# A change to a kernel

A Trainium2 kernel in Tile for eight cores. Each change is traced through the code before it is run; then its result is given, and at the end why.

## The inputs

From the reference program:

~~~python
D_MODEL = 1024
BATCH = 1
SEQ = 512
DEPTH = 1
A_HEADS = 16
A_HEAD_DIM = 64
A_WIDTH = A_HEADS * A_HEAD_DIM
DILATED_PATTERNS = ((128, 1), (512, 4), (2048, 16))
N_BUCKETS = 32
MAX_EXACT = N_BUCKETS // 2
MAX_DISTANCE = 2048
M_HEADS = 4
M_WIDTH = 2 * D_MODEL
M_HEAD_DIM = M_WIDTH // M_HEADS
CONV_K = 4
QKV_BLOCK = 4
CHUNK = 64
EPS = 1e-6
N_IN = 4 * A_WIDTH + 3 * M_WIDTH + 2 * D_MODEL
SPLIT_POINTS = (A_WIDTH, 2 * A_WIDTH, 3 * A_WIDTH, 4 * A_WIDTH, 4 * A_WIDTH + M_WIDTH, 4 * A_WIDTH + 2 * M_WIDTH, 4 * A_WIDTH + 3 * M_WIDTH)
kernel_name = 'hybrid_dilated_attn_mlstm_gated'
_first_inputs = setup_float32
_narrow_inputs = setup_float32
~~~

The reference program's inputs, by name, type and shape, before any split over the cores:

~~~text
x: bfloat16 [1, 512, 1024]
norm_in_g: bfloat16 [1, 1024]
w_in: bfloat16 [1, 1024, 12288]
gate_b: bfloat16 [1, 2048]
conv_w: bfloat16 [1, 4, 2048]
conv_b: bfloat16 [1, 2048]
wq_m: bfloat16 [1, 512, 4, 4]
wk_m: bfloat16 [1, 512, 4, 4]
wv_m: bfloat16 [1, 512, 4, 4]
w_if: bfloat16 [1, 6144, 8]
b_if: bfloat16 [1, 8]
head_norm_g: bfloat16 [1, 2048]
skip_m: bfloat16 [1, 2048]
w_pa: bfloat16 [1, 1024, 1024]
w_pb: bfloat16 [1, 2048, 1024]
w_out: bfloat16 [1, 1024, 1024]
rel_bias: bfloat16 [32, 16]
norm_out_g: bfloat16 [1024]
~~~

## The kernel

This version passes the check below. Parts that the changes do not touch are left out, as marked.

~~~python
import math
import numpy as np
import ml_dtypes
from concourse import mybir
import concourse.bass as bass
from concourse.libnrt import PhysicalAddress, get_dma_mask_from_physical, logical_to_physical_core_id
BF = mybir.dt.bfloat16
F32 = mybir.dt.float32
ACTF = mybir.ActivationFunctionType
ALU = mybir.AluOpType
AX = mybir.AxisListType
GROUPS = [list(range(8))]
EPS = 1e-6
HD = ("core_a", "core_b")
ALL = ("core_a", "core_b", "hbm")
SET_LN = "natural_log_exp_and_others"
def input_shard_spec():
    return {
        "conv_w": (None, None, HD),
        "conv_b": (None, HD),
        "head_norm_g": (None, HD),
        "skip_m": (None, HD),
        "wq_m": (None, HD, None, None),
        "wk_m": (None, HD, None, None),
        "wv_m": (None, HD, None, None),
        "gate_b": (None, ALL),
    }
def _bucket(d):
    if d < 16:
        return d
    v = np.float32(np.log(np.float32(d) / np.float32(16.0)))
    v = np.float32(np.float32(v / np.float32(math.log(2048 / 16))) * np.float32(16.0))
    return min(16 + int(v), 31)
def _consts():
    bf = ml_dtypes.bfloat16
    oh = np.zeros((34, 640), np.float32)
# ... lines 37 to 44 left out
        oh[_bucket(d), x] = 1.0
        logn[x] = math.log(n)
    hi = logn.astype(bf).astype(np.float32)
    oh[32] = hi
    oh[33] = np.where(logn < -1e29, 0.0, logn - hi)
    oh = oh[:, ::-1].copy()
    p = np.arange(128)
    ident = np.eye(128, dtype=np.float32)
    mask4 = (p[:, None] // 4 == p[None, :] // 4).astype(np.float32)
    im = np.concatenate([ident, mask4, np.ones((128, 128)), ident[::-1], (p[:, None] % 4 == np.arange(4)[None, :])], 1)
# ... lines 55 to 59 left out
        perm = np.zeros((64, 64), np.float32)
# ... lines 61 to 70 left out
        perm[36, 26] = 1
        perm[37, 27] = 1
# ... lines 73 to 77 left out
def kernel(tc, ins, outs):
    nc = tc.nc
    oh_n, im_n, pc_n = _consts()
    oh_d = nc.inline_tensor(oh_n, name="c_onehot")
    im_d = nc.inline_tensor(im_n, name="c_im")
    pc_d = nc.inline_tensor(pc_n, name="c_pc")
    bt_d = nc.dram_tensor("bias_row", [2, 640], F32)
    x_in = ins["x"]
    wv_ = ins["w_in"][0].rearrange("(k p) n -> p k n", p=128)
    with tc.sbuf_pool(name="sb", bufs=1) as sb, tc.sbuf_pool(name="wk", bufs=2) as wk, \
            tc.psum_pool(name="ps", bufs=7) as psp, tc.psum_pool(name="pa", bufs=1) as pap, \
            tc.manual_schedule():
        def ps(shape=(128, 512), dt=F32, name="psb"):
            return psp.tile(list(shape), dt, name=name, tag="ps")
        xs = sb.tile([128, 4, 1024], BF, name="xs")
        xv = x_in[0].rearrange("(a p) d -> p a d", p=128)
        im = sb.tile([128, 516], BF, name="im")
        sv = sb.tile([38, 128], BF, name="sv")
# ... lines 96 to 101 left out
        mask4 = im[:, 128:256]
        ones = im[:, 256:384]
        aident = im[:, 384:512]
        pid_g = nc.gpsimd.partition_id()
# ... lines 106 to 109 left out
        pc = sb.tile([128, 384], BF, name="pc")
        nc.gpsimd.dma_start(out=pc[:], in_=pc_d[bass.ds(pid_g * 128, 128), :])
        cmask = pc[:, 0:64]
        perm = pc[0:38, 64:92]
        sel = pc[0:64, 128:384]
        w_a = sb.tile([128, 8, 768], BF, name="w_a", tag="big_a")
        w_xm = w_a[:, :, 0:256]
        w_at = w_a[:, :, 256:768].rearrange("p k (i n) -> p k i n", i=4)
        w_g = sb.tile([128, 8, 256], BF, name="w_g")
# ... lines 119 to 124 left out
        compc = sb.tile([128, 3, 6, 4], BF, name="compc")
        wifc = sb.tile([128, 6, 8], BF, name="wifc")
# ... lines 127 to 130 left out
        w_oz = sb.tile([128, 2, 8, 512], BF, name="w_oz", tag="big_oz")
        w_o = w_oz[:, 0]
# ... lines 133 to 136 left out
        bifc = sb.tile([128, 8], BF, name="bifc")
        nc.gpsimd.dma_start(out=bifc[:], in_=ins["b_if"][0].partition_broadcast(128))
        oh = sb.tile([34, 640], BF, name="oh")
        nc.gpsimd.dma_start(out=oh[:], in_=oh_d[:, :])
        rb = sb.tile([34, 2], BF, name="rb")
        nc.gpsimd.memset(rb[32:34, :], 1.0)
        nc.gpsimd.dma_start(out=rb[0:32, :], in_=ins["rel_bias"][:, bass.ds(pid_g * 2, 2)])
# ... lines 144 to 146 left out
        xmr = sb.tile([128, 2, 516], BF, name="xmr")
        xcr = sb.tile([128, 2, 512], BF, name="xcr")
        gall = sb.tile([64, 2, 512], BF, name="gall")
        gr = sb.tile([128, 8, 2, 64], BF, name="gr")
        yar = sb.tile([128, 8, 64], BF, name="yar")
        ymr = sb.tile([128, 8, 4, 32], BF, name="ymr")
        fall = sb.tile([128, 8, 512], BF, name="fall")
        def pair_send(cc, sem, dst, src):
            for arm in tc.SwitchCoreId([mybir.EngineType.Pool], n=128):
                me = int(arm) % 128
                to = logical_to_physical_core_id(arm.logical ^ 1, arm.node_id_4, trn_type="TRN2")
                pa_ = PhysicalAddress.from_phys(to, node_id=arm.node_id_4)
                mask = get_dma_mask_from_physical(me, to)
                assert mask == 0xFFFF
                cc.remote_dma(dst, src, remote_sem=sem, pid=pa_.pnc, routing_id=pa_.rid, dma_engine_mask=mask)
            cc.wait_inc(sem, 16, acquire=[dst])
        flat = lambda t: t[:].rearrange("p a f -> p (a f)")
        pid_v = nc.vector.partition_id()
        h_v = pid_v % 2
        hd_v = pid_v // 2
        eps_t = sb.tile([128, 1], F32, name="eps_t")
        nc.vector.memset(eps_t[:], EPS)
        one1 = sb.tile([1, 1], F32, name="one1")
        nc.vector.memset(one1[:], 1.0)
        xm = sb.tile([128, 2, 516], BF, name="xm")
        nc.vector.memset(xm[:, :, 0:4], 0.0)
        zr = sb.tile([128, 512], F32, name="zr")
        nc.vector.memset(zr[:], 0.0)
        kz = sb.tile([128, 2, 512], BF, name="kz")
        vz = sb.tile([128, 2, 4, 128], BF, name="vz")
        nc.vector.memset(kz[:], 0.0)
        with tc.collective(replica_groups=GROUPS, shared_outs=[xmr[:], xcr[:], gall[:], gr[:], yar[:], ymr[:], fall[:]], sems=7) as cc:
            sm = cc.sems
            wu = ps()
            for _ in range(9):
                nc.tensor.matmul(wu[:], lhsT=kz[:, 0, 0:128], rhs=kz[:, 0, :], start=True, stop=True)
            ss = sb.tile([128, 4], F32, name="ss")
            rx = sb.tile([128, 4], F32, name="rx")
            dr = sb.tile([128, 4, 128], BF, name="dr")
            svt = sb.tile([128, 28], F32, name="svt")
            def rms_tile(t):
                junk = wk.tile([128, 1024], BF, name="junk")
                if t % 2 == 0:
                    nc.vector.tensor_tensor_reduce(out=junk[:], in0=xs[:, t, :], in1=xs[:, t, :], scale=1.0, scalar=0.0, op0=ALU.mult, op1=ALU.add, accum_out=ss[:, t:t + 1])
                else:
                    nc.scalar.activation(out=junk[:], in_=xs[:, t, :], func=ACTF.Square, accum_out=ss[:, t:t + 1])
            def rms_pair(t):
                nc.scalar.activation(out=rx[:, t:t + 2], in_=ss[:, t:t + 2], func=ACTF.Ln, scale=1.0 / 1024, bias=eps_t[:])
                nc.scalar.activation(out=rx[:, t:t + 2], in_=rx[:, t:t + 2], func=ACTF.Exp, scale=-0.5)
            def rms_diag(t):
                for q in (t, t + 1):
                    nc.vector.tensor_scalar(out=dr[:, q, :], in0=ident, scalar1=rx[:, q:q + 1], scalar2=None, op0=ALU.mult)
            def xt_mm(p, k, ts):
                for t in ts:
                    nc.tensor.matmul(p[:, 128 * t:128 * t + 128], lhsT=xs[:, t, 128 * k:128 * k + 128], rhs=dr[:, t, :], start=True, stop=True)
# ... lines 202 to 212 left out
            nc.vector.memset(vz[:], 0.0)
            gin = lambda k: svt[:, k:k + 1]
            cw = lambda tap, c: svt[:, 8 + 2 * tap + c:9 + 2 * tap + c]
            cb = lambda c: svt[:, 16 + c:17 + c]
            hng = lambda c: svt[:, 18 + c:19 + c]
            skp = lambda c: svt[:, 22 + c:23 + c]
            xT = sb.tile([128, 8, 512], BF, name="xT")
            xTo = sb.tile([128, 8, 256], BF, name="xTo", tag="xTo")
            def xt_evac(p, k):
                if k % 2 == 0:
                    nc.vector.tensor_scalar(out=xT[:, k, :], in0=p[:], scalar1=gin(k), scalar2=None, op0=ALU.mult)
                else:
                    nc.scalar.activation(out=xT[:, k, :], in_=p[:], func=ACTF.Copy, scale=gin(k))
# ... lines 226 to 231 left out
            pxm = [ps(name="xmp") for _ in range(2)]
            xm_mm = lambda c, k: nc.tensor.matmul(pxm[c][:], lhsT=w_xm[:, k, 128 * c:128 * c + 128], rhs=xT[:, k, :], start=(k == 0), stop=(k == 7))
            for k in range(5, 8):
                p = ps(name="xtp")
# ... lines 236 to 241 left out
            nc.scalar.preload_act_table(ACTF.Silu)
            nc.scalar.activation(out=xm[:, 0, 4:516], in_=pxm[0][:], func=ACTF.Copy)
            for k in range(8):
                nc.vector.tensor_copy(xTo[:, k, :], xT[:, k, bass.ds(h_v, 256, step=2)])
            for k in range(8):
                xm_mm(1, k)
            svq = ps([128, 28], name="svq")
            nc.tensor.matmul(svq[:], lhsT=sv[:], rhs=perm, start=True, stop=True)
            nc.vector.tensor_copy(xm[:, 1, 4:516], pxm[1][:])
            nc.vector.tensor_copy(svt[:, 8:28], svq[:, 8:28])
            pair_send(cc, sm[0], flat(xmr), flat(xm))
            cdg = sb.tile([128, 2, 4, 128], BF, name="cdg", tag="cdg")
            for c in range(2):
                for tap in range(4):
                    nc.vector.tensor_scalar(out=cdg[:, c, tap, :], in0=ident, scalar1=cw(tap, c), scalar2=None, op0=ALU.mult)
            tho = sb.tile([128, 4, 256], BF, name="tho")
            szm = sb.tile([128, 4, 256], BF, name="szm")
            def own_proj(w, dst, fn, sc, c2):
                p = ps()
                for c in range(2):
                    for k in range(8):
                        nc.tensor.matmul(p[:, 256 * c:256 * c + 256], lhsT=w[:, k, 128 * (2 * c2 + c):128 * (2 * c2 + c) + 128], rhs=xTo[:, k, :], start=(k == 0), stop=(k == 7))
                nc.scalar.activation(out=dst[:, 2 * c2:2 * c2 + 2, :], in_=p[:].rearrange("p (a b) -> p a b", a=2), func=fn, scale=sc)
            own_proj(w_o, tho, ACTF.Tanh, 0.5, 0)
            comp = sb.tile([128, 3, 4, 4], BF, name="comp")
            nc.vector.tensor_copy(compc[:, :, 4:6, :], compc[:, :, 0:2, :])
            nc.vector.tensor_copy(comp[:], compc[:, :, bass.ds(h_v * 2, 4), :])
            wexp = sb.tile([128, 6, 4, 8], BF, name="wexp")
            nc.vector.tensor_tensor(out=wexp[:], in0=wifc[:].unsqueeze(2).to_broadcast([128, 6, 4, 8]), in1=im[:, 512:516].unsqueeze(1).unsqueeze(3).to_broadcast([128, 6, 4, 8]), op=ALU.mult)
            bd = sb.tile([128, 3, 4, 32, 4], BF, name="bd")
            for i in (1, 0, 2):
                for c in range(4):
                    nc.gpsimd.tensor_tensor(out=bd[:, i, c], in0=mask4.rearrange("p (g o) -> p g o", o=4), in1=comp[:, i, c].unsqueeze(1).to_broadcast([128, 32, 4]), op=ALU.mult)
            bdm = lambda i, c: bd[:, i, c].rearrange("p g o -> p (g o)")
            xc = sb.tile([128, 2, 512], BF, name="xc")
            for c in range(2):
                p = ps()
                for tap in range(4):
                    nc.tensor.matmul(p[:], lhsT=cdg[:, c, tap, :], rhs=xm[:, c, 1 + tap:513 + tap], start=(tap == 0), stop=(tap == 3))
                nc.scalar.activation(out=xc[:, c, :], in_=p[:], func=ACTF.Silu, bias=cb(c))
            wep = ps([128, 192], name="wep")
            nc.tensor.matmul(wep[:], lhsT=mask4, rhs=wexp[:].rearrange("p a o n -> p (a o n)"), start=True, stop=True)
            wtmp = sb.tile([128, 3, 8, 8], F32, name="wtmp")
            for i in range(3):
                nc.vector.tensor_tensor(out=wtmp[:, i], in0=wep[:, 64 * i:64 * i + 64].rearrange("p (q n) -> p q n", n=8), in1=comp[:, i, 0:2].rearrange("p c o -> p (c o)").unsqueeze(2).to_broadcast([128, 8, 8]), op=ALU.mult)
            wpr = sb.tile([128, 3, 2, 8], F32, name="wpr")
            nc.vector.tensor_reduce(out=wpr[:].rearrange("p i c n -> p (i c) n"), in_=wtmp[:].rearrange("p i (c o) n -> p (i c) n o", c=2), axis=AX.X, op=ALU.add)
            wgc = sb.tile([128, 2, 2, 8], BF, name="wgc")
            nc.vector.tensor_tensor(out=wgc[:, 0], in0=wpr[:, 0], in1=wpr[:, 1], op=ALU.add)
            nc.vector.tensor_copy(wgc[:, 1], wpr[:, 2])
            own_proj(w_o, tho, ACTF.Tanh, 0.5, 1)
            pair_send(cc, sm[1], flat(xcr), flat(xc))
            gp = ps([8, 512], name="gp")
            for c in range(2):
# ... lines 296 to 298 left out
            gl = sb.tile([8, 2, 512], BF, name="gl")
            nc.vector.tensor_copy(gl[:, 0, :], gp[:])
            gl_last = nc.vector.tensor_tensor(out=gl[:, 1, :], in0=gp[:], in1=gl[:, 0, :], op=ALU.subtract)
            inc = cc.remote_dma_broadcast_einops(flat(gall), flat(gl), remote_sem=sm[2], repeat="R p f -> S (R p) f")
            cc.wait_inc(sm[2], inc, acquire=[gall[:]])
            w_pa = sb.tile([128, 8, 1024], BF, name="w_pa")
            w_pb0 = sb.tile([128, 8, 1024], BF, name="w_pb0")
            w_pb1 = sb.tile([128, 8, 1024], BF, name="w_pb1", tag="big_oz")
# ... lines 307 to 309 left out
            for i in range(4):
                d_ = nc.sync.dma_start(out=w_pb0[:, 2 * i:2 * i + 2, :], in_=wpbv[:, 2 * i:2 * i + 2, :])
                if i == 0:
                    tc.add_manual_dep(d_.ins, gl_last.ins.name, mybir.DependencyInfo(mybir.DependencyClass.Sync, mybir.DependencyReason.DATA), reason="stream after the gate exchange")
            for i in range(4):
                nc.sync.dma_start(out=w_pb1[:, 2 * i:2 * i + 2, :], in_=wpbv[:, 8 + 2 * i:10 + 2 * i, :])
            xt = sb.tile([128, 512], BF, name="xt")
            gout = sb.tile([128, 512], BF, name="gout")
# ... lines 318 to 320 left out
            w_out = sb.tile([128, 8, 1024], BF, name="w_out", tag="big_a")
            for half in range(2):
                for h in range(2):
                    nc.sync.dma_start(out=xt[64 * half + 32 * h:64 * half + 32 * h + 32, :], in_=xtok[h, :, 512 * half:512 * half + 512])
                nc.sync.dma_start(out=gout[64 * half:64 * half + 64, :], in_=ins["norm_out_g"][512 * half:512 * half + 512].partition_broadcast(64))
            own_proj(w_z, szm, ACTF.Silu, 1.0, 0)
            bp0 = ps([2, 512], name="bp0")
            nc.tensor.matmul(bp0[:], lhsT=rb[:], rhs=oh[:, 0:512], start=True, stop=True)
            bp1 = ps([2, 128], name="bp1")
            nc.tensor.matmul(bp1[:], lhsT=rb[:], rhs=oh[:, 512:640], start=True, stop=True)
            brow = sb.tile([2, 640], F32, name="brow", tag="dd")
            nc.vector.tensor_copy(brow[:, 0:512], bp0[:])
            nc.vector.tensor_copy(brow[:, 512:640], bp1[:])
            nc.gpsimd.dma_start(out=bt_d[:, :], in_=brow[:])
            own_proj(w_z, szm, ACTF.Silu, 1.0, 1)
            nc.scalar.preload_act_table_set(SET_LN)
            biff = sb.tile([128, 2], F32, name="biff")
            nc.vector.tensor_copy(biff[:], bifc[:, bass.ds(hd_v, 2, step=4)])
            gbh = sb.tile([128, 2], F32, name="gbh")
            nc.vector.tensor_scalar(out=gbh[:], in0=svt[:, 26:28], scalar1=0.5, scalar2=None, op0=ALU.mult)
            xco = sb.tile([128, 4, 256], BF, name="xco")
            nc.vector.tensor_copy(xco[:, 0:2, :], xc[:, :, bass.ds(h_v, 256, step=2)])
            nc.vector.tensor_copy(xco[:, 2:4, :], xcr[:, :, bass.ds(h_v, 256, step=2)])
            pairm = sb.tile([128, 128], F32, name="pairm")
            for i in range(2):
                nc.vector.tensor_tensor(out=pairm[:, 64 * i:64 * i + 64], in0=ident[:, 0:64], in1=ident[:, 64:128], op=ALU.add)
            mb = sb.tile([128, 2, 512], F32, name="mb")
            bta = bt_d[:, :]
            nc.gpsimd.dma_start(out=mb[:], in_=bass.AP(bta.tensor, 1, [[1, 128], [640, 2], [1, 512]]))
# ... lines 350 to 354 left out
            lx = sb.tile([128, 512], F32, name="lx", tag="t_a")
            nc.scalar.activation(out=lx[:], in_=pf[:], func=ACTF.Abs, bias=biff[:, 1:2])
            mn = sb.tile([128, 512], F32, name="mn", tag="t_b")
# ... lines 358 to 360 left out
            kT = sb.tile([128, 4, 512], BF, name="kT")
            qTm = sb.tile([128, 4, 256], BF, name="qTm")
            vm = sb.tile([128, 4, 512], BF, name="vm")
# ... lines 364 to 372 left out
            Fc = sb.tile([128, 512], F32, name="Fc")
            nc.vector.tensor_tensor_scan(out=Fc[:], data0=mn[:], data1=lx[:], initial=0.0, op0=ALU.add, op1=ALU.subtract)
            av = sb.tile([128, 512], F32, name="av")
            nc.vector.scalar_tensor_tensor(out=av[:], in0=pi[:], scalar=biff[:, 0:1], in1=Fc[:], op0=ALU.add, op1=ALU.subtract)
            Mc = sb.tile([128, 512], F32, name="Mc")
# ... lines 378 to 383 left out
            for t in range(4):
# ... lines 385 to 387 left out
                nc.scalar.activation(out=vm[:, t, :], in_=p[:], func=ACTF.Copy)
            def rev(a):
                b = a.rearrange("p (a b) -> p a b", b=128)
                d = [list(z) for z in b.ap]
                return bass.AP(b.tensor, b.offset + 127 * d[2][0], [d[0], d[1], [-d[2][0], 128]])
# ... lines 393 to 398 left out
            ac = sb.tile([128, 4], F32, name="ac")
            nc.vector.tensor_copy(ac[:], acp[:])
            Mo = sb.tile([128, 256], F32, name="Mo")
            nc.vector.tensor_copy(Mo[:], Mc[:, bass.ds(h_v, 256, step=2)])
            off = [0, 256, 448, 576]
            dd = sb.tile([128, 640], F32, name="dd", tag="dd")
# ... lines 405 to 407 left out
            ee = sb.tile([128, 640], BF, name="ee")
            nc.scalar.activation(out=ee[:], in_=dd[:], func=ACTF.Exp, scale=-1.0)
            em2 = sb.tile([128, 256], F32, name="em2")
# ... lines 411 to 416 left out
            qT = sb.tile([128, 512], BF, name="qT")
# ... lines 418 to 428 left out
            pt = sb.tile([128, 640], BF, name="pt")
# ... lines 430 to 435 left out
            pz = ps(name="pz")
# ... lines 437 to 440 left out
            yT = pap.tile([128, 512], F32, name="yT", tag="yT")
            def att(ti):
                nk = 128 * (ti + 1)
                sc = []
                for a in range(2):
                    p = ps()
                    nc.tensor.matmul(p[:, 0:nk], lhsT=qT[:, 128 * ti:128 * ti + 128], rhs=kz[:, a, 0:nk], start=True, stop=True)
                    sbt = wk.tile([128, 512], F32, name="sbt")
                    mx = wk.tile([128, 4], F32, name="mx", bufs=4)
                    nc.vector.tensor_tensor_reduce(out=sbt[:, 0:nk], in0=p[:, 0:nk], in1=mb[:, a, 384 - 128 * ti:512], scale=-1.0, scalar=3.0e38, op0=ALU.add, op1=ALU.min, accum_out=mx[:, 0:1])
                    pe = wk.tile([128, 512], BF, name="pe", bufs=4)
                    nc.scalar.activation(out=pe[:, 0:nk], in_=sbt[:, 0:nk], func=ACTF.Exp, scale=-1.0, bias=mx[:, 0:1], accum_out=mx[:, 1:2])
                    sc.append((pe, mx))
                return sc
            def att2(ti, sc):
                nk = 128 * (ti + 1)
                for a in range(2):
                    pe, mx = sc[a]
                    nc.vector.reciprocal(mx[:, 2:3], mx[:, 1:2])
                    dg = wk.tile([128, 128], BF, name="dg")
                    nc.vector.tensor_scalar(out=dg[:], in0=aident, scalar1=mx[:, 2:3], scalar2=0.5, op0=ALU.mult, op1=ALU.mult)
                    p2 = ps()
                    for st in range(ti + 1):
                        nc.tensor.matmul(p2[:, 128 * st:128 * st + 128], lhsT=pe[:, 128 * st:128 * st + 128], rhs=dg[:], start=True, stop=True)
                    ptt = wk.tile([128, 512], BF, name="ptt")
                    nc.scalar.activation(out=ptt[:, 0:nk], in_=p2[:, 0:nk], func=ACTF.Copy)
                    sc[a] = ptt
            def att3(ti, sc):
                for a in range(2):
                    for st in range(ti + 1):
                        nc.tensor.matmul(yT[:, 128 * ti:128 * ti + 128], lhsT=vz[:, a, st, :], rhs=sc[a][:, 128 * st:128 * st + 128], start=(a == 0 and st == 0), stop=(a == 1 and st == ti))
            s0 = att(0)
            ab = sb.tile([128, 4, 256], BF, name="ab")
            bb = sb.tile([128, 4, 256], BF, name="bb")
# ... lines 475 to 478 left out
            d2 = sb.tile([128, 256], F32, name="d2")
            nc.scalar.activation(out=d2[:], in_=dn[:], func=ACTF.Square)
            uu = sb.tile([128, 2, 4, 256], BF, name="uu", tag="xTo")
# ... lines 482 to 490 left out
            for c in range(4):
                nc.vector.tensor_scalar(out=ab[:, c, :], in0=szm[:, c, :], scalar1=hng(c), scalar2=None, op0=ALU.mult)
                nc.vector.tensor_scalar(out=bb[:, c, :], in0=xco[:, c, :], scalar1=skp(c), scalar2=None, op0=ALU.mult)
            nc.gpsimd.tensor_tensor(out=bb[:], in0=bb[:], in1=szm[:], op=ALU.mult)
            pg = [ps(name="pg") for _ in range(2)]
            def g_mm(c):
                for k in range(8):
                    nc.tensor.matmul(pg[c][:], lhsT=w_g[:, k, 128 * c:128 * c + 128], rhs=xT[:, k, :], start=(k == 0), stop=(k == 7))
# ... lines 499 to 502 left out
            mu = sb.tile([128, 256], F32, name="mu")
            mub = sb.tile([128, 256], BF, name="mub")
            va = sb.tile([128, 256], F32, name="va")
            rsd = sb.tile([128, 256], BF, name="rsd")
            ysd = sb.tile([128, 8, 4, 32], BF, name="ysd")
            w1 = sb.tile([128, 4, 256], BF, name="w1", tag="cdg")
# ... lines 509 to 512 left out
            nc.vector.tensor_scalar(out=va[:], in0=va[:], scalar1=2.0 ** -60, scalar2=2.0 ** 60, op0=ALU.max, op1=ALU.min)
            nc.scalar.activation(out=va[:], in_=va[:], func=ACTF.Ln)
            nc.scalar.activation(out=rsd[:], in_=va[:], func=ACTF.Exp, scale=-0.5)
# ... lines 516 to 520 left out
            inc = cc.remote_dma_broadcast_einops(ymr[:].rearrange("p r c t -> p r (c t)"), ysd[:].rearrange("p r c t -> p r (c t)"), remote_sem=sm[5], rearrange="R p S f -> S p R f")
            cc.wait_inc(sm[5], inc, acquire=[ymr[:]])
            g_mm(0)
            s1 = att(1)
            att2(0, s0)
            s2 = att(2)
            att3(0, s0)
            att2(1, s1)
            g_mm(1)
# ... lines 530 to 532 left out
            att3(2, s2)
            att2(3, s3)
            att3(3, s3)
            nc.scalar.preload_act_table(ACTF.Tanh)
            thz = sb.tile([128, 512], BF, name="thz")
            sz = sb.tile([128, 512], BF, name="sz")
            nc.scalar.activation(out=thz[:], in_=pz[:], func=ACTF.Tanh, scale=0.5)
            nc.vector.scalar_tensor_tensor(out=sz[:], in0=thz[:], scalar=1.0, in1=pz[:], op0=ALU.add, op1=ALU.mult)
            ysa = sb.tile([128, 8, 64], BF, name="ysa")
            for h in range(2):
                nc.vector.tensor_tensor(out=ysa[:, :, 32 * h:32 * h + 32], in0=yT[:].rearrange("p (s i h) -> p h s i", s=8, h=2)[:, h], in1=sz[:].rearrange("p (s i h) -> p h s i", s=8, h=2)[:, h], op=ALU.mult)
            inc = cc.remote_dma_broadcast_einops(yar[:], ysa[:], remote_sem=sm[4], rearrange="R p S f -> S p R f")
            cc.wait_inc(sm[4], inc, acquire=[yar[:]])
            gsd = sb.tile([128, 8, 2, 64], BF, name="gsd")
            for c in range(2):
                for h in range(2):
                    nc.scalar.activation(out=gsd[:, :, c, 32 * h:32 * h + 32], in_=pg[c][:].rearrange("p (s i h) -> p h s i", s=8, h=2)[:, h], func=ACTF.Tanh, scale=0.5, bias=gbh[:, c:c + 1])
            inc = cc.remote_dma_broadcast_einops(gr[:].rearrange("p r c t -> p r (c t)"), gsd[:].rearrange("p r c t -> p r (c t)"), remote_sem=sm[3], rearrange="R p S f -> S p R f")
            cc.wait_inc(sm[3], inc, acquire=[gr[:]])
            nc.scalar.preload_act_table_set(SET_LN)
            grv = gr[:].rearrange("p r c t -> p (r c) t")
            pm = pap.tile([128, 512], F32, name="pm", tag="yT")
# ... lines 555 to 561 left out
            mg2 = sb.tile([128, 8, 64], F32, name="mg2", tag="t_a")
# ... lines 563 to 567 left out
            mg1 = sb.tile([128, 8, 64], F32, name="mg1", tag="t_b")
            mg = sb.tile([128, 8, 64], BF, name="mg")
# ... lines 570 to 577 left out
            hh = sb.tile([128, 512], F32, name="hh", tag="t_c")
            nc.vector.scalar_tensor_tensor(out=hh[:], in0=po[:], scalar=0.5, in1=xt[:], op0=ALU.mult, op1=ALU.add)
            hj = sb.tile([128, 512], BF, name="hj")
            so = sb.tile([128, 1], F32, name="so")
            nc.scalar.activation(out=hj[:], in_=hh[:], func=ACTF.Square, accum_out=so[:])
            pso = ps([128, 1], name="pso")
            nc.tensor.matmul(pso[:], lhsT=pairm[:], rhs=so[:], start=True, stop=True)
            ro = sb.tile([128, 2], F32, name="ro")
            nc.scalar.activation(out=ro[:, 0:1], in_=pso[:], func=ACTF.Ln, scale=1.0 / 1024, bias=eps_t[:])
            nc.scalar.activation(out=ro[:, 1:2], in_=ro[:, 0:1], func=ACTF.Exp, scale=-0.5)
            fin = sb.tile([128, 512], BF, name="fin")
            nc.vector.scalar_tensor_tensor(out=fin[:], in0=hh[:], scalar=ro[:, 1:2], in1=gout[:], op0=ALU.mult, op1=ALU.mult)
            inc = cc.remote_dma_broadcast_einops(fall[:], fin[:], remote_sem=sm[6], repeat="R p f -> S p R f")
            cc.wait_inc(sm[6], inc, acquire=[fall[:]])
# ... lines 592 to 597 left out
~~~

## The check

Each version is built for the chip and then run in the instruction-level simulator with its race detector on. The run must end, and the outputs must be finite and agree with the reference within bounds. A version can fail by a data race, a semaphore race, a deadlock, NaN or inf, wrong values, a read of memory that it has not written, or a refusal by the build. The simulator fills memory that was never written with NaN and refuses most reads of bytes that still belong to an earlier tile. Tile gives a tile its slot at its first write; tiles of one tag take their slots in the order in which the code first writes them, while other ready work may be reordered; a deadlock over slots is found when the kernel is built. The race detector takes semaphore waits and drains, with what follows from them, as order. Queue order serves between TensorE's matmuls and transposes, except in the row-tile case below; on another engine it does not order a compute instruction's write after an earlier compute instruction's read, whatever the distance. It also counts as data races, when nothing orders them, two engines on one PSUM bank and 32-partition quadrant, reads included; two matmuls from different row tiles of one tiling mode into one bank and quadrant; and two Pool instructions in which different Q7 cores both read or both write the same 16 partitions, the cores being counted from each operand's start partition. A wait on an engine's compute instruction covers its earlier compute instructions. Most reads of SBUF or PSUM bytes last written under another tensor's name are refused, padding included.

## Change 1, to the kernel above

~~~diff
--- before.py
+++ after.py
@@ -107,6 +107,11 @@
         pid_s = nc.sync.partition_id()
         hd_s = pid_s // 2
         oth_s = hd_s * 4 + 1 - pid_s
+        oh = sb.tile([34, 640], BF, name="oh")
+        nc.gpsimd.dma_start(out=oh[:], in_=oh_d[:, :])
+        rb = sb.tile([34, 2], BF, name="rb")
+        nc.gpsimd.memset(rb[32:34, :], 1.0)
+        nc.gpsimd.dma_start(out=rb[0:32, :], in_=ins["rel_bias"][:, bass.ds(pid_g * 2, 2)])
         pc = sb.tile([128, 384], BF, name="pc")
         nc.gpsimd.dma_start(out=pc[:], in_=pc_d[bass.ds(pid_g * 128, 128), :])
         cmask = pc[:, 0:64]
@@ -136,11 +141,6 @@
             nc.sync.dma_start(out=w_oz[:, a, :, 256:512], in_=wv_[:, :, bass.ds(oth_s * 256 + base, 256)])
         bifc = sb.tile([128, 8], BF, name="bifc")
         nc.gpsimd.dma_start(out=bifc[:], in_=ins["b_if"][0].partition_broadcast(128))
-        oh = sb.tile([34, 640], BF, name="oh")
-        nc.gpsimd.dma_start(out=oh[:], in_=oh_d[:, :])
-        rb = sb.tile([34, 2], BF, name="rb")
-        nc.gpsimd.memset(rb[32:34, :], 1.0)
-        nc.gpsimd.dma_start(out=rb[0:32, :], in_=ins["rel_bias"][:, bass.ds(pid_g * 2, 2)])
         for i in (1, 0, 2, 3):
             nc.sync.dma_start(out=w_at[:, :, i, :], in_=wv_[:, :, bass.ds(pid_s * 128 + 1024 * i, 128)])
         nc.sync.dma_start(out=w_g[:], in_=wv_[:, :, bass.ds(pid_s * 256 + 10240, 256)])
@@ -166,26 +166,32 @@
         hd_v = pid_v // 2
         eps_t = sb.tile([128, 1], F32, name="eps_t")
         nc.vector.memset(eps_t[:], EPS)
+        mhalf = sb.tile([128, 1], F32, name="mhalf")
+        nc.vector.memset(mhalf[:], -0.5)
         one1 = sb.tile([1, 1], F32, name="one1")
         nc.vector.memset(one1[:], 1.0)
         xm = sb.tile([128, 2, 516], BF, name="xm")
         nc.vector.memset(xm[:, :, 0:4], 0.0)
         zr = sb.tile([128, 512], F32, name="zr")
-        nc.vector.memset(zr[:], 0.0)
         kz = sb.tile([128, 2, 512], BF, name="kz")
         vz = sb.tile([128, 2, 4, 128], BF, name="vz")
-        nc.vector.memset(kz[:], 0.0)
+        wz = sb.tile([128, 512], BF, name="wz")
+        nc.vector.memset(wz[:], 0.0)
+        nc.vector.memset(fall[:], 0.0)
+        nc.gpsimd.memset(kz[:], 0.0)
+        nc.gpsimd.memset(vz[:], 0.0)
+        nc.gpsimd.memset(zr[:], 0.0)
         with tc.collective(replica_groups=GROUPS, shared_outs=[xmr[:], xcr[:], gall[:], gr[:], yar[:], ymr[:], fall[:]], sems=7) as cc:
             sm = cc.sems
             wu = ps()
             for _ in range(9):
-                nc.tensor.matmul(wu[:], lhsT=kz[:, 0, 0:128], rhs=kz[:, 0, :], start=True, stop=True)
+                nc.tensor.matmul(wu[:], lhsT=wz[:, 0:128], rhs=wz[:], start=True, stop=True)
             ss = sb.tile([128, 4], F32, name="ss")
             rx = sb.tile([128, 4], F32, name="rx")
             dr = sb.tile([128, 4, 128], BF, name="dr")
             svt = sb.tile([128, 28], F32, name="svt")
             def rms_tile(t):
-                junk = wk.tile([128, 1024], BF, name="junk")
+                junk = wk.tile([128, 1024], BF, name="junk", tag="sbt")
                 if t % 2 == 0:
                     nc.vector.tensor_tensor_reduce(out=junk[:], in0=xs[:, t, :], in1=xs[:, t, :], scale=1.0, scalar=0.0, op0=ALU.mult, op1=ALU.add, accum_out=ss[:, t:t + 1])
                 else:
@@ -210,7 +216,6 @@
             nc.vector.tensor_copy(svt[:, 0:8], svp[:, 0:8])
             rms_diag(0)
             rms_diag(2)
-            nc.vector.memset(vz[:], 0.0)
             gin = lambda k: svt[:, k:k + 1]
             cw = lambda tap, c: svt[:, 8 + 2 * tap + c:9 + 2 * tap + c]
             cb = lambda c: svt[:, 16 + c:17 + c]
@@ -229,6 +234,8 @@
             for k in range(5):
                 xt_mm(pk[k], k, (2, 3))
                 xt_evac(pk[k], k)
+            svq = ps([128, 28], name="svq")
+            nc.tensor.matmul(svq[:], lhsT=sv[:], rhs=perm, start=True, stop=True)
             pxm = [ps(name="xmp") for _ in range(2)]
             xm_mm = lambda c, k: nc.tensor.matmul(pxm[c][:], lhsT=w_xm[:, k, 128 * c:128 * c + 128], rhs=xT[:, k, :], start=(k == 0), stop=(k == 7))
             for k in range(5, 8):
@@ -241,19 +248,48 @@
             xm_mm(0, 7)
             nc.scalar.preload_act_table(ACTF.Silu)
             nc.scalar.activation(out=xm[:, 0, 4:516], in_=pxm[0][:], func=ACTF.Copy)
+            nc.vector.tensor_copy(svt[:, 8:28], svq[:, 8:28])
             for k in range(8):
                 nc.vector.tensor_copy(xTo[:, k, :], xT[:, k, bass.ds(h_v, 256, step=2)])
             for k in range(8):
                 xm_mm(1, k)
-            svq = ps([128, 28], name="svq")
-            nc.tensor.matmul(svq[:], lhsT=sv[:], rhs=perm, start=True, stop=True)
-            nc.vector.tensor_copy(xm[:, 1, 4:516], pxm[1][:])
-            nc.vector.tensor_copy(svt[:, 8:28], svq[:, 8:28])
-            pair_send(cc, sm[0], flat(xmr), flat(xm))
             cdg = sb.tile([128, 2, 4, 128], BF, name="cdg", tag="cdg")
             for c in range(2):
                 for tap in range(4):
                     nc.vector.tensor_scalar(out=cdg[:, c, tap, :], in0=ident, scalar1=cw(tap, c), scalar2=None, op0=ALU.mult)
+            nc.vector.tensor_copy(xm[:, 1, 4:516], pxm[1][:])
+            bp0 = ps([2, 512], name="bp0")
+            nc.tensor.matmul(bp0[:], lhsT=rb[:], rhs=oh[:, 0:512], start=True, stop=True)
+            bp1 = ps([2, 128], name="bp1")
+            nc.tensor.matmul(bp1[:], lhsT=rb[:], rhs=oh[:, 512:640], start=True, stop=True)
+            pair_send(cc, sm[0], flat(xmr), flat(xm))
+            comp = sb.tile([128, 3, 4, 4], BF, name="comp")
+            nc.vector.tensor_copy(compc[:, :, 4:6, :], compc[:, :, 0:2, :])
+            nc.vector.tensor_copy(comp[:], compc[:, :, bass.ds(h_v * 2, 4), :])
+            wexp = sb.tile([128, 6, 4, 8], BF, name="wexp")
+            nc.vector.tensor_tensor(out=wexp[:], in0=wifc[:].unsqueeze(2).to_broadcast([128, 6, 4, 8]), in1=im[:, 512:516].unsqueeze(1).unsqueeze(3).to_broadcast([128, 6, 4, 8]), op=ALU.mult)
+            wep = ps([128, 192], name="wep")
+            nc.tensor.matmul(wep[:], lhsT=mask4, rhs=wexp[:].rearrange("p a o n -> p (a o n)"), start=True, stop=True)
+            brow = sb.tile([2, 640], F32, name="brow", tag="dd")
+            nc.vector.tensor_copy(brow[:, 0:512], bp0[:])
+            nc.vector.tensor_copy(brow[:, 512:640], bp1[:])
+            nc.gpsimd.dma_start(out=bt_d[:, :], in_=brow[:])
+            wtmp = sb.tile([128, 3, 8, 8], F32, name="wtmp")
+            for i in range(3):
+                nc.vector.tensor_tensor(out=wtmp[:, i], in0=wep[:, 64 * i:64 * i + 64].rearrange("p (q n) -> p q n", n=8), in1=comp[:, i, 0:2].rearrange("p c o -> p (c o)").unsqueeze(2).to_broadcast([128, 8, 8]), op=ALU.mult)
+            wpr = sb.tile([128, 3, 2, 8], F32, name="wpr")
+            nc.vector.tensor_reduce(out=wpr[:].rearrange("p i c n -> p (i c) n"), in_=wtmp[:].rearrange("p i (c o) n -> p (i c) n o", c=2), axis=AX.X, op=ALU.add)
+            wgc = sb.tile([128, 2, 2, 8], BF, name="wgc")
+            nc.vector.tensor_tensor(out=wgc[:, 0], in0=wpr[:, 0], in1=wpr[:, 1], op=ALU.add)
+            nc.vector.tensor_copy(wgc[:, 1], wpr[:, 2])
+            mb = sb.tile([128, 2, 512], F32, name="mb")
+            bta = bt_d[:, :]
+            nc.gpsimd.dma_start(out=mb[:], in_=bass.AP(bta.tensor, 1, [[1, 128], [640, 2], [1, 512]]))
+            bd = sb.tile([128, 3, 4, 32, 4], BF, name="bd")
+            for i in (1, 0, 2):
+                for c in range(4):
+                    nc.gpsimd.tensor_tensor(out=bd[:, i, c], in0=mask4.rearrange("p (g o) -> p g o", o=4), in1=comp[:, i, c].unsqueeze(1).to_broadcast([128, 32, 4]), op=ALU.mult)
+            bdm = lambda i, c: bd[:, i, c].rearrange("p g o -> p (g o)")
             tho = sb.tile([128, 4, 256], BF, name="tho")
             szm = sb.tile([128, 4, 256], BF, name="szm")
             def own_proj(w, dst, fn, sc, c2):
@@ -263,33 +299,12 @@
                         nc.tensor.matmul(p[:, 256 * c:256 * c + 256], lhsT=w[:, k, 128 * (2 * c2 + c):128 * (2 * c2 + c) + 128], rhs=xTo[:, k, :], start=(k == 0), stop=(k == 7))
                 nc.scalar.activation(out=dst[:, 2 * c2:2 * c2 + 2, :], in_=p[:].rearrange("p (a b) -> p a b", a=2), func=fn, scale=sc)
             own_proj(w_o, tho, ACTF.Tanh, 0.5, 0)
-            comp = sb.tile([128, 3, 4, 4], BF, name="comp")
-            nc.vector.tensor_copy(compc[:, :, 4:6, :], compc[:, :, 0:2, :])
-            nc.vector.tensor_copy(comp[:], compc[:, :, bass.ds(h_v * 2, 4), :])
-            wexp = sb.tile([128, 6, 4, 8], BF, name="wexp")
-            nc.vector.tensor_tensor(out=wexp[:], in0=wifc[:].unsqueeze(2).to_broadcast([128, 6, 4, 8]), in1=im[:, 512:516].unsqueeze(1).unsqueeze(3).to_broadcast([128, 6, 4, 8]), op=ALU.mult)
-            bd = sb.tile([128, 3, 4, 32, 4], BF, name="bd")
-            for i in (1, 0, 2):
-                for c in range(4):
-                    nc.gpsimd.tensor_tensor(out=bd[:, i, c], in0=mask4.rearrange("p (g o) -> p g o", o=4), in1=comp[:, i, c].unsqueeze(1).to_broadcast([128, 32, 4]), op=ALU.mult)
-            bdm = lambda i, c: bd[:, i, c].rearrange("p g o -> p (g o)")
             xc = sb.tile([128, 2, 512], BF, name="xc")
             for c in range(2):
                 p = ps()
                 for tap in range(4):
                     nc.tensor.matmul(p[:], lhsT=cdg[:, c, tap, :], rhs=xm[:, c, 1 + tap:513 + tap], start=(tap == 0), stop=(tap == 3))
                 nc.scalar.activation(out=xc[:, c, :], in_=p[:], func=ACTF.Silu, bias=cb(c))
-            wep = ps([128, 192], name="wep")
-            nc.tensor.matmul(wep[:], lhsT=mask4, rhs=wexp[:].rearrange("p a o n -> p (a o n)"), start=True, stop=True)
-            wtmp = sb.tile([128, 3, 8, 8], F32, name="wtmp")
-            for i in range(3):
-                nc.vector.tensor_tensor(out=wtmp[:, i], in0=wep[:, 64 * i:64 * i + 64].rearrange("p (q n) -> p q n", n=8), in1=comp[:, i, 0:2].rearrange("p c o -> p (c o)").unsqueeze(2).to_broadcast([128, 8, 8]), op=ALU.mult)
-            wpr = sb.tile([128, 3, 2, 8], F32, name="wpr")
-            nc.vector.tensor_reduce(out=wpr[:].rearrange("p i c n -> p (i c) n"), in_=wtmp[:].rearrange("p i (c o) n -> p (i c) n o", c=2), axis=AX.X, op=ALU.add)
-            wgc = sb.tile([128, 2, 2, 8], BF, name="wgc")
-            nc.vector.tensor_tensor(out=wgc[:, 0], in0=wpr[:, 0], in1=wpr[:, 1], op=ALU.add)
-            nc.vector.tensor_copy(wgc[:, 1], wpr[:, 2])
-            own_proj(w_o, tho, ACTF.Tanh, 0.5, 1)
             pair_send(cc, sm[1], flat(xcr), flat(xc))
             gp = ps([8, 512], name="gp")
             for c in range(2):
@@ -301,6 +316,7 @@
             gl_last = nc.vector.tensor_tensor(out=gl[:, 1, :], in0=gp[:], in1=gl[:, 0, :], op=ALU.subtract)
             inc = cc.remote_dma_broadcast_einops(flat(gall), flat(gl), remote_sem=sm[2], repeat="R p f -> S (R p) f")
             cc.wait_inc(sm[2], inc, acquire=[gall[:]])
+            own_proj(w_o, tho, ACTF.Tanh, 0.5, 1)
             w_pa = sb.tile([128, 8, 1024], BF, name="w_pa")
             w_pb0 = sb.tile([128, 8, 1024], BF, name="w_pb0")
             w_pb1 = sb.tile([128, 8, 1024], BF, name="w_pb1", tag="big_oz")
@@ -324,14 +340,6 @@
                     nc.sync.dma_start(out=xt[64 * half + 32 * h:64 * half + 32 * h + 32, :], in_=xtok[h, :, 512 * half:512 * half + 512])
                 nc.sync.dma_start(out=gout[64 * half:64 * half + 64, :], in_=ins["norm_out_g"][512 * half:512 * half + 512].partition_broadcast(64))
             own_proj(w_z, szm, ACTF.Silu, 1.0, 0)
-            bp0 = ps([2, 512], name="bp0")
-            nc.tensor.matmul(bp0[:], lhsT=rb[:], rhs=oh[:, 0:512], start=True, stop=True)
-            bp1 = ps([2, 128], name="bp1")
-            nc.tensor.matmul(bp1[:], lhsT=rb[:], rhs=oh[:, 512:640], start=True, stop=True)
-            brow = sb.tile([2, 640], F32, name="brow", tag="dd")
-            nc.vector.tensor_copy(brow[:, 0:512], bp0[:])
-            nc.vector.tensor_copy(brow[:, 512:640], bp1[:])
-            nc.gpsimd.dma_start(out=bt_d[:, :], in_=brow[:])
             own_proj(w_z, szm, ACTF.Silu, 1.0, 1)
             nc.scalar.preload_act_table_set(SET_LN)
             biff = sb.tile([128, 2], F32, name="biff")
@@ -344,9 +352,6 @@
             pairm = sb.tile([128, 128], F32, name="pairm")
             for i in range(2):
                 nc.vector.tensor_tensor(out=pairm[:, 64 * i:64 * i + 64], in0=ident[:, 0:64], in1=ident[:, 64:128], op=ALU.add)
-            mb = sb.tile([128, 2, 512], F32, name="mb")
-            bta = bt_d[:, :]
-            nc.gpsimd.dma_start(out=mb[:], in_=bass.AP(bta.tensor, 1, [[1, 128], [640, 2], [1, 512]]))
             pi = ps()
             pf = ps()
             for q, o in ((pf, 128), (pi, 0)):
@@ -358,6 +363,12 @@
             nc.vector.tensor_scalar(out=mn[:], in0=pf[:], scalar1=biff[:, 1:2], scalar2=0.0, op0=ALU.add, op1=ALU.min)
             nc.scalar.activation(out=lx[:], in_=lx[:], func=ACTF.Exp, scale=-1.0)
             nc.scalar.activation(out=lx[:], in_=lx[:], func=ACTF.Ln, bias=1.0)
+            nc.scalar.preload_act_table(ACTF.Tanh)
+            ab = sb.tile([128, 4, 256], BF, name="ab")
+            bb = sb.tile([128, 4, 256], BF, name="bb")
+            nc.gpsimd.tensor_tensor(out=ab[:], in0=szm[:], in1=svt[:, 18:22].unsqueeze(2).to_broadcast([128, 4, 256]), op=ALU.mult)
+            nc.gpsimd.tensor_tensor(out=bb[:], in0=xco[:], in1=svt[:, 22:26].unsqueeze(2).to_broadcast([128, 4, 256]), op=ALU.mult)
+            nc.gpsimd.tensor_tensor(out=bb[:], in0=bb[:], in1=szm[:], op=ALU.mult)
             kT = sb.tile([128, 4, 512], BF, name="kT")
             qTm = sb.tile([128, 4, 256], BF, name="qTm")
             vm = sb.tile([128, 4, 512], BF, name="vm")
@@ -426,6 +437,43 @@
             pv = p[:].rearrange("p (t c) -> p t c", c=128)
             nc.scalar.activation(out=vz[:, 0, :, 0:64], in_=pv[:, :, 0:64], func=ACTF.Copy)
             nc.scalar.activation(out=vz[:, 1, :, 64:128], in_=pv[:, :, 64:128], func=ACTF.Copy)
+            yT = pap.tile([128, 512], F32, name="yT", tag="yT")
+            def att(ti):
+                nk = 128 * (ti + 1)
+                sc = []
+                for a in range(2):
+                    p = ps()
+                    nc.tensor.matmul(p[:, 0:nk], lhsT=qT[:, 128 * ti:128 * ti + 128], rhs=kz[:, a, 0:nk], start=True, stop=True)
+                    sbt = wk.tile([128, 512], F32, name="sbt", tag="sbt")
+                    mx = wk.tile([128, 4], F32, name="mx", bufs=8)
+                    nc.vector.tensor_tensor_reduce(out=sbt[:, 0:nk], in0=p[:, 0:nk], in1=mb[:, a, 384 - 128 * ti:512], scale=-1.0, scalar=3.0e38, op0=ALU.add, op1=ALU.min, accum_out=mx[:, 0:1])
+                    pe = wk.tile([128, 128 * (ti + 1)], BF, name="pe%d" % ti)
+                    nc.scalar.activation(out=pe[:, 0:nk], in_=sbt[:, 0:nk], func=ACTF.Exp, scale=-1.0, bias=mx[:, 0:1], accum_out=mx[:, 1:2])
+                    sc.append((pe, mx))
+                return sc
+            def attd(sc):
+                for a in range(2):
+                    pe, mx = sc[a]
+                    nc.vector.reciprocal(mx[:, 2:3], mx[:, 1:2])
+                    dg = wk.tile([128, 128], BF, name="dg", bufs=8)
+                    nc.vector.tensor_scalar(out=dg[:], in0=aident, scalar1=mx[:, 2:3], scalar2=0.5, op0=ALU.mult, op1=ALU.mult)
+                    sc[a] = (pe, dg)
+            def att2(ti, sc):
+                nk = 128 * (ti + 1)
+                for a in range(2):
+                    pe, dg = sc[a]
+                    p2 = ps()
+                    for st in range(ti + 1):
+                        nc.tensor.matmul(p2[:, 128 * st:128 * st + 128], lhsT=pe[:, 128 * st:128 * st + 128], rhs=dg[:], start=True, stop=True)
+                    ptt = wk.tile([128, 512], BF, name="ptt", bufs=4)
+                    nc.scalar.activation(out=ptt[:, 0:nk], in_=p2[:, 0:nk], func=ACTF.Copy)
+                    sc[a] = ptt
+            def att3(ti, sc):
+                for a in range(2):
+                    for st in range(ti + 1):
+                        nc.tensor.matmul(yT[:, 128 * ti:128 * ti + 128], lhsT=vz[:, a, st, :], rhs=sc[a][:, 128 * st:128 * st + 128], start=(a == 0 and st == 0), stop=(a == 1 and st == ti))
+            s0 = att(0)
+            s1 = att(1)
             pt = sb.tile([128, 640], BF, name="pt")
             for t in range(4):
                 n = 256 - 64 * t
@@ -433,45 +481,17 @@
                 for c in range(4):
                     nc.tensor.matmul(p[:, 0:n], lhsT=kT[:, c, 128 * t:128 * t + 128], rhs=qTm[:, c, 64 * t:256], start=(c == 0), stop=(c == 3))
                 nc.vector.scalar_tensor_tensor(out=pt[:, off[t]:off[t] + n], in0=p[:, 0:n], scalar=1.0 / math.sqrt(512.0), in1=ee[:, off[t]:off[t] + n], op0=ALU.mult, op1=ALU.mult)
+            s2 = att(2)
             pz = ps(name="pz")
             for k in range(8):
                 nc.tensor.matmul(pz[:], lhsT=w_at[:, k, 3, :], rhs=xT[:, k, :], start=(k == 0), stop=(k == 7))
             for i in range(4):
                 nc.sync.dma_start(out=w_out[:, 2 * i:2 * i + 2, :], in_=wouv[:, 2 * i:2 * i + 2, :])
-            yT = pap.tile([128, 512], F32, name="yT", tag="yT")
-            def att(ti):
-                nk = 128 * (ti + 1)
-                sc = []
-                for a in range(2):
-                    p = ps()
-                    nc.tensor.matmul(p[:, 0:nk], lhsT=qT[:, 128 * ti:128 * ti + 128], rhs=kz[:, a, 0:nk], start=True, stop=True)
-                    sbt = wk.tile([128, 512], F32, name="sbt")
-                    mx = wk.tile([128, 4], F32, name="mx", bufs=4)
-                    nc.vector.tensor_tensor_reduce(out=sbt[:, 0:nk], in0=p[:, 0:nk], in1=mb[:, a, 384 - 128 * ti:512], scale=-1.0, scalar=3.0e38, op0=ALU.add, op1=ALU.min, accum_out=mx[:, 0:1])
-                    pe = wk.tile([128, 512], BF, name="pe", bufs=4)
-                    nc.scalar.activation(out=pe[:, 0:nk], in_=sbt[:, 0:nk], func=ACTF.Exp, scale=-1.0, bias=mx[:, 0:1], accum_out=mx[:, 1:2])
-                    sc.append((pe, mx))
-                return sc
-            def att2(ti, sc):
-                nk = 128 * (ti + 1)
-                for a in range(2):
-                    pe, mx = sc[a]
-                    nc.vector.reciprocal(mx[:, 2:3], mx[:, 1:2])
-                    dg = wk.tile([128, 128], BF, name="dg")
-                    nc.vector.tensor_scalar(out=dg[:], in0=aident, scalar1=mx[:, 2:3], scalar2=0.5, op0=ALU.mult, op1=ALU.mult)
-                    p2 = ps()
-                    for st in range(ti + 1):
-                        nc.tensor.matmul(p2[:, 128 * st:128 * st + 128], lhsT=pe[:, 128 * st:128 * st + 128], rhs=dg[:], start=True, stop=True)
-                    ptt = wk.tile([128, 512], BF, name="ptt")
-                    nc.scalar.activation(out=ptt[:, 0:nk], in_=p2[:, 0:nk], func=ACTF.Copy)
-                    sc[a] = ptt
-            def att3(ti, sc):
-                for a in range(2):
-                    for st in range(ti + 1):
-                        nc.tensor.matmul(yT[:, 128 * ti:128 * ti + 128], lhsT=vz[:, a, st, :], rhs=sc[a][:, 128 * st:128 * st + 128], start=(a == 0 and st == 0), stop=(a == 1 and st == ti))
-            s0 = att(0)
-            ab = sb.tile([128, 4, 256], BF, name="ab")
-            bb = sb.tile([128, 4, 256], BF, name="bb")
+            thz = sb.tile([128, 512], BF, name="thz")
+            sz = sb.tile([128, 512], BF, name="sz")
+            nc.scalar.activation(out=thz[:], in_=pz[:], func=ACTF.Tanh, scale=0.5)
+            attd(s0)
+            attd(s1)
             dn = ps([128, 256], name="dn")
             for t in range(4):
                 n = 256 - 64 * t
@@ -488,10 +508,8 @@
                 nc.scalar.activation(out=uu[:, 1, c, :], in_=uu[:, 0, c, :], func=ACTF.Square)
             nc.vector.tensor_tensor(out=d2[:], in0=d2[:], in1=em2[:], op=ALU.max)
             nc.vector.tensor_scalar(out=d2[:], in0=d2[:], scalar1=4.0 * EPS, scalar2=2.0 ** 60, op0=ALU.mult, op1=ALU.min)
-            for c in range(4):
-                nc.vector.tensor_scalar(out=ab[:, c, :], in0=szm[:, c, :], scalar1=hng(c), scalar2=None, op0=ALU.mult)
-                nc.vector.tensor_scalar(out=bb[:, c, :], in0=xco[:, c, :], scalar1=skp(c), scalar2=None, op0=ALU.mult)
-            nc.gpsimd.tensor_tensor(out=bb[:], in0=bb[:], in1=szm[:], op=ALU.mult)
+            nc.vector.scalar_tensor_tensor(out=sz[:], in0=thz[:], scalar=1.0, in1=pz[:], op0=ALU.add, op1=ALU.mult)
+            att2(0, s0)
             pg = [ps(name="pg") for _ in range(2)]
             def g_mm(c):
                 for k in range(8):
@@ -511,8 +529,7 @@
             nc.vector.scalar_tensor_tensor(out=va[:], in0=st0[:, 256:512], scalar=1.0 / 512, in1=d2[:], op0=ALU.mult, op1=ALU.add)
             nc.vector.tensor_tensor(out=va[:], in0=va[:], in1=mu[:], op=ALU.subtract)
             nc.vector.tensor_scalar(out=va[:], in0=va[:], scalar1=2.0 ** -60, scalar2=2.0 ** 60, op0=ALU.max, op1=ALU.min)
-            nc.scalar.activation(out=va[:], in_=va[:], func=ACTF.Ln)
-            nc.scalar.activation(out=rsd[:], in_=va[:], func=ACTF.Exp, scale=-0.5)
+            nc.gpsimd.tensor_tensor(out=rsd[:], in0=va[:], in1=mhalf[:].to_broadcast([128, 256]), op=ALU.pow)
             nc.vector.tensor_scalar(out=mub[:], in0=st0[:, 0:256], scalar1=1.0 / 512, scalar2=None, op0=ALU.mult)
             nc.vector.tensor_tensor(out=w1[:], in0=uu[:, 0], in1=bc(mub), op=ALU.subtract)
             nc.vector.tensor_tensor(out=w1[:], in0=w1[:], in1=ab[:], op=ALU.mult)
@@ -520,24 +537,18 @@
             nc.vector.tensor_tensor(out=ysd[:].rearrange("p s c i -> p c s i"), in0=w1[:].rearrange("p c (s i) -> p c s i", s=8), in1=bb[:].rearrange("p c (s i) -> p c s i", s=8), op=ALU.add)
             inc = cc.remote_dma_broadcast_einops(ymr[:].rearrange("p r c t -> p r (c t)"), ysd[:].rearrange("p r c t -> p r (c t)"), remote_sem=sm[5], rearrange="R p S f -> S p R f")
             cc.wait_inc(sm[5], inc, acquire=[ymr[:]])
+            att2(1, s1)
             g_mm(0)
-            s1 = att(1)
-            att2(0, s0)
-            s2 = att(2)
+            attd(s2)
             att3(0, s0)
-            att2(1, s1)
-            g_mm(1)
             att3(1, s1)
             s3 = att(3)
             att2(2, s2)
+            g_mm(1)
+            attd(s3)
             att3(2, s2)
             att2(3, s3)
             att3(3, s3)
-            nc.scalar.preload_act_table(ACTF.Tanh)
-            thz = sb.tile([128, 512], BF, name="thz")
-            sz = sb.tile([128, 512], BF, name="sz")
-            nc.scalar.activation(out=thz[:], in_=pz[:], func=ACTF.Tanh, scale=0.5)
-            nc.vector.scalar_tensor_tensor(out=sz[:], in0=thz[:], scalar=1.0, in1=pz[:], op0=ALU.add, op1=ALU.mult)
             ysa = sb.tile([128, 8, 64], BF, name="ysa")
             for h in range(2):
                 nc.vector.tensor_tensor(out=ysa[:, :, 32 * h:32 * h + 32], in0=yT[:].rearrange("p (s i h) -> p h s i", s=8, h=2)[:, h], in1=sz[:].rearrange("p (s i h) -> p h s i", s=8, h=2)[:, h], op=ALU.mult)
@@ -549,7 +560,6 @@
                     nc.scalar.activation(out=gsd[:, :, c, 32 * h:32 * h + 32], in_=pg[c][:].rearrange("p (s i h) -> p h s i", s=8, h=2)[:, h], func=ACTF.Tanh, scale=0.5, bias=gbh[:, c:c + 1])
             inc = cc.remote_dma_broadcast_einops(gr[:].rearrange("p r c t -> p r (c t)"), gsd[:].rearrange("p r c t -> p r (c t)"), remote_sem=sm[3], rearrange="R p S f -> S p R f")
             cc.wait_inc(sm[3], inc, acquire=[gr[:]])
-            nc.scalar.preload_act_table_set(SET_LN)
             grv = gr[:].rearrange("p r c t -> p (r c) t")
             pm = pap.tile([128, 512], F32, name="pm", tag="yT")
             for j in range(8):
@@ -583,12 +593,20 @@
             pso = ps([128, 1], name="pso")
             nc.tensor.matmul(pso[:], lhsT=pairm[:], rhs=so[:], start=True, stop=True)
             ro = sb.tile([128, 2], F32, name="ro")
-            nc.scalar.activation(out=ro[:, 0:1], in_=pso[:], func=ACTF.Ln, scale=1.0 / 1024, bias=eps_t[:])
-            nc.scalar.activation(out=ro[:, 1:2], in_=ro[:, 0:1], func=ACTF.Exp, scale=-0.5)
+            nc.vector.tensor_scalar(out=ro[:, 0:1], in0=pso[:], scalar1=1.0 / 1024, scalar2=EPS, op0=ALU.mult, op1=ALU.add)
+            nc.gpsimd.tensor_tensor(out=ro[:, 1:2], in0=ro[:, 0:1], in1=mhalf[:], op=ALU.pow)
             fin = sb.tile([128, 512], BF, name="fin")
             nc.vector.scalar_tensor_tensor(out=fin[:], in0=hh[:], scalar=ro[:, 1:2], in1=gout[:], op0=ALU.mult, op1=ALU.mult)
-            inc = cc.remote_dma_broadcast_einops(fall[:], fin[:], remote_sem=sm[6], repeat="R p f -> S p R f")
-            cc.wait_inc(sm[6], inc, acquire=[fall[:]])
+            masks = lambda node: [get_dma_mask_from_physical(logical_to_physical_core_id(r, node, trn_type="TRN2"), logical_to_physical_core_id(0, node, trn_type="TRN2")) for r in range(8)]
+            total = sum(bin(m).count("1") for m in masks(0))
+            assert total == sum(bin(m).count("1") for m in masks(1))
+            for arm in tc.SwitchCoreId([mybir.EngineType.Pool], n=512):
+                r = arm.logical % 8
+                to = logical_to_physical_core_id(arm.logical - r, arm.node_id_4, trn_type="TRN2")
+                pa_ = PhysicalAddress.from_phys(to, node_id=arm.node_id_4)
+                cc.remote_dma(fall[:, r, :], fin[:], remote_sem=sm[6], pid=pa_.pnc, routing_id=pa_.rid, dma_engine_mask=get_dma_mask_from_physical(int(arm) % 128, to))
+                if r == 0:
+                    cc.wait_inc(sm[6], total, acquire=[fall[:]])
         ov = outs[0][0].rearrange("(r i h) (f c) -> f h i r c", r=8, h=2, f=2)
         for half in range(2):
             for h in range(2):
~~~

### Trace

1. Hunks, in order.
   - `oh`, `rb` loads and `memset(rb[32:34])` move ahead of `pc` on Pool.
   - New `mhalf`, `wz`; `fall` zeroed on VectorE; `kz`, `vz`, `zr` zeroed on Pool; warm-up matmuls read `wz`.
   - `junk` joins tag `sbt`; the VectorE `vz` memset goes.
   - `svq`, `bp0/bp1`, `wep`, `brow`, `mb`, `bd` and the gate weights move earlier (tags `ps`, `dd`); `own_proj(w_o,…,1)` moves later.
   - `ab`, `bb` go to Pool; a Tanh preload is added.
   - Attention is reordered: `pe%d`, `mx` 8, `dg` 8, `ptt` 4, new `attd`; `thz`, `sz` move earlier.
   - `rsd` and `ro` use Pool `pow`; a later SET_LN preload goes.
   - The final broadcast becomes a send to rank 0 on `sm[6]`.

2. `rb` bytes: `memset(rb[32:34, :], 1.0)` and the DMA to `rb[0:32, :]` cover 34 partitions. `bp0` and `bp1` read all 34 in K, and `oh` is loaded whole. The written bytes are complete, under their own names.

3. Warm-up: `wz` is zeroed on VectorE before the first `wu` matmul, [128,128] by [128,512], one bank. `zr`, `kz`, `vz` are whole-tile memsets before any printed reader. Moving them to Pool leaves every byte initialised.

4. Do the new Pool memsets have a harmful neighbour? Pool's printed compute instructions are now, in order: `memset(rb[32:34])`, then DMA issues, then `memset(kz[:])`, `memset(vz[:])`, `memset(zr[:])`. Counting cores from the operand's start, `rb[32:34]` starts at partition 32, so core 0 writes partitions 32-33. `kz[:]` starts at 0, so core 2 writes partitions 32-47. Two different Q7 cores thus both write the partition group 32-47, which the check names as a data race even though the tensors differ.

5. What could order those two? `kz` is at its first write and has no printed earlier accessor, so its memset needs no wait for data. The `rb[0:32]` DMA touches other partitions than the memset, so no overlapping access requires a wait. The DMAs of `oh`, `rb`, `pc` and `bifc` are issues with no printed dependence on a later Pool completion. The Trainium skill's GPSIMD page says consecutive Pool instructions are not a barrier between cores and that the producer's semaphore must be waited for. The matmul that reads `rb` comes after the collective is entered, too late to order `kz`. The printed lines give no wait from `rb`'s memset to `kz`'s.

6. Did the old text have the pair? There, the next printed Pool compute after `memset(rb[32:34])` was the `bd` multiply, inside the collective, after `pair_send` with its `cc.wait_inc(sm[0], 16…)`, and dependent on VectorE's `comp`. The full-partition Pool write right behind it, before the collective, is new here. Among `kz`, `vz` and `zr` themselves, all start at 0, so each core keeps its own group and they do not conflict. Pool DMAs in left-out lines could only add a wait by accident.

7. `junk` under `sbt`: 1024×2 = 2048 bytes, and `sbt` is 512×4 = 2048 bytes, two slots. Four `junk` writes come first, then eight `sbt`. Each `sbt` is read only over `0:nk`, which the same instruction's reduce wrote. No foreign bytes are read.

8. PSUM, early: `svq` holds a bank until `svt[:, 8:28]` is copied, before `cdg` needs `cw`. Then `pxm[1]`, `bp0`, `bp1`, `wep` need at most four banks beside brief ones, under seven. VectorE drains `pxm[1]` before `brow`; none of these waits for a later matmul.

9. `brow` and `dd` share a slot: `brow` ends with its DMA to `bt_d`; `mb` reads DRAM after that; `dd` is written later. `brow` columns 0:512 and 512:640 fill 640. That closes.

10. `own_proj(w_o, tho, …, 1)` now follows `gl` but precedes the first `w_pb1` write in the code; `w_oz` is released after it and `w_z`. `own_proj` needs nothing from the sync queue's later DMAs, so no cycle.

11. Pool `ab` and `bb`: `svt[:, 18:22]` equals `hng(0..3)`, and `22:26` equals `skp(0..3)`. Operands are in SBUF, [128,4,256]. Values match the removed loops.

12. Attention slots. `mx`: 2 per `att`, 8 in all, 8 slots. `pe0..pe3`: two each, two slots. `dg`: 8 of 8. `ptt`: `att2(0)` and `att2(1)` fill four; `att3(0)` frees two before `att2(2)`, and `att3(1)` two before `att2(3)`. The seven `ps` banks: `pz` ends at `sz`, before `att2(0)`. After `g_mm(0)` one is held, after `g_mm(1)` two, leaving five for the two `p2` of `att2(3)`. `attd(s3)` precedes `att2(3)`. No cycle appears.

13. `pow`: `rsd` is `va` to the power -0.5 with `va` clamped to [2^-60, 2^60], giving finite results up to 2^30. `ro[:, 0:1]` is mean plus EPS, positive; VectorE reads the single PSUM input, Pool reads only SBUF. The arithmetic matches exp(-0.5·ln).

14. Final send: eight arms write `fall[:, r, :]` on rank 0, distinct 512-column rows. `total` sums the mask bit counts, consistent with 16 for mask 0xFFFF in `pair_send`; only rank 0 waits. On the others `fall` holds memset zeros, so their reads are written. Lines around the output store are partly left out, so which core's output is compared is not settled here.

15. Weighing: slots, shapes and values close. What remains is step 4's pair, core 0 and core 2 both writing partitions 32-47 before any printed wait, near the start of the program. A left-out line or an automatic wait could order it; otherwise the detector reports it first. The rank-0 send is the lesser doubt. The forecast is a data race on Pool.

Verdict before the run: it fails with a data race (chance of passing: 30 in 100).

### Result

The version passed the check.

## Why change 1 passed

A near version was refused by the build:

~~~text
AssertionError: tensor_scalar on nc.gpsimd: op0=max and op1=pow must each be one of bypass, add, subtract, mult, max, min, is_equal, is_gt, is_ge, is_le, is_lt, the Pool engine's TENSOR_SCALAR op set (neuron-cc: NCC_IXCG966 "Instruction engine check failed (Pool)"; a bit-vector op pair is a Vector-engine-only form there, NCC_IBIR766). not_equal and the bit-vector ops run on nc.vector.tensor_scalar; divide, pow, mod and abs_max on neither engine's tensor_scalar
~~~

From that version to this one:

~~~diff
--- before.py
+++ after.py
@@ -167,4 +167,6 @@
         eps_t = sb.tile([128, 1], F32, name="eps_t")
         nc.vector.memset(eps_t[:], EPS)
+        mhalf = sb.tile([128, 1], F32, name="mhalf")
+        nc.vector.memset(mhalf[:], -0.5)
         one1 = sb.tile([1, 1], F32, name="one1")
         nc.vector.memset(one1[:], 1.0)
@@ -527,5 +529,6 @@
             nc.vector.scalar_tensor_tensor(out=va[:], in0=st0[:, 256:512], scalar=1.0 / 512, in1=d2[:], op0=ALU.mult, op1=ALU.add)
             nc.vector.tensor_tensor(out=va[:], in0=va[:], in1=mu[:], op=ALU.subtract)
-            nc.gpsimd.tensor_scalar(out=rsd[:], in0=va[:], scalar1=2.0 ** -60, scalar2=-0.5, op0=ALU.max, op1=ALU.pow)
+            nc.vector.tensor_scalar(out=va[:], in0=va[:], scalar1=2.0 ** -60, scalar2=2.0 ** 60, op0=ALU.max, op1=ALU.min)
+            nc.gpsimd.tensor_tensor(out=rsd[:], in0=va[:], in1=mhalf[:].to_broadcast([128, 256]), op=ALU.pow)
             nc.vector.tensor_scalar(out=mub[:], in0=st0[:, 0:256], scalar1=1.0 / 512, scalar2=None, op0=ALU.mult)
             nc.vector.tensor_tensor(out=w1[:], in0=uu[:, 0], in1=bc(mub), op=ALU.subtract)
@@ -592,5 +595,5 @@
             ro = sb.tile([128, 2], F32, name="ro")
             nc.vector.tensor_scalar(out=ro[:, 0:1], in0=pso[:], scalar1=1.0 / 1024, scalar2=EPS, op0=ALU.mult, op1=ALU.add)
-            nc.gpsimd.tensor_scalar(out=ro[:, 1:2], in0=ro[:, 0:1], scalar1=-0.5, scalar2=None, op0=ALU.pow)
+            nc.gpsimd.tensor_tensor(out=ro[:, 1:2], in0=ro[:, 0:1], in1=mhalf[:], op=ALU.pow)
             fin = sb.tile([128, 512], BF, name="fin")
             nc.vector.scalar_tensor_tensor(out=fin[:], in0=hh[:], scalar=ro[:, 1:2], in1=gout[:], op0=ALU.mult, op1=ALU.mult)
~~~

The version holds; its riskiest new operation is the Pool power. The near version put `pow` in a `tensor_scalar`: `op0=ALU.max, op1=ALU.pow` for `rsd`. The build refused that line: of the pair, `max` is in Pool's `TENSOR_SCALAR` set and `pow` is not, and `pow` runs on neither engine's `tensor_scalar`. The message names only this line; the `ro` line, with `op0=ALU.pow`, breaks the same rule.

The deciding rule comes from the message. That `nc.gpsimd.tensor_tensor` takes `pow` is shown only by this version's build.

The passing lines make the exponent a tensor: `mhalf` is set whole to -0.5 by VectorE. It is read as `mhalf[:].to_broadcast([128, 256])` for `rsd` and as `mhalf[:]`, [128, 1], for `ro`. All Pool operands are in SBUF, as the Trainium skill's PSUM page requires; VectorE reads `pso`. The `max` goes to VectorE with a `min`, so `va` lies in [2^-60, 2^60] and the power in [2^-30, 2^30], finite.

The Pool pair that the trace blamed raised no report. Which wait orders it is not printed; likely Tile adds one, since it generates the semaphores.

On a chip. No chip run of this version is shown, and a pass in the simulator leaves that open.

The trace in hindsight. Steps 5, 6 and 15 went wrong. Step 4's core count for `memset(rb[32:34, :], 1.0)` against `memset(kz[:], 0.0)` is right, but steps 5 and 15 weighed the lack of a printed wait as the lack of a wait, in a kernel whose semaphores Tile generates.

Step 6 excused the old text through `cc.wait_inc(sm[0], 16…)`. That call only declares a gain and holds no engine. The old `bd` multiply waits on VectorE's `comp`, which no printed line makes depend on `rb`'s memset. So the passing kernel already had the pair, core 0 and core 2 on 32-47, without a printed wait: the code showed that the argument proved too much.

Step 13 checked values and memories of `pow` but not whether the op is legal in that instruction form, the place the near version failed.

Step 14 says only rank 0 waits. After the join every core's read of `fall` waits for the largest count, the others being padded up to it. `total` was not computed there either.

To carry over. When a change moves arithmetic to Pool, check the op against that instruction form's set, not only operands and values. Before calling a new Pool pair unordered, test the same argument on the passing text.
